# A change to a kernel

A Trainium2 kernel in raw Bass. Each change is traced through the code before it is run; then its result is given, and at the end why.

## The inputs

From the reference program:

~~~python
D_MODEL = 1024
BATCH = 1
SEQ = 256
DEPTH = 1
GRID_W = 64
CTX_LEN = 256
EPS = 1e-6
RET_HEADS = 4
RET_QK_DIM = 256
RET_V_DIM = 512
RET_CHUNK = 128
ATTN_HEADS = 8
ATTN_KV_HEADS = 2
ATTN_HEAD_DIM = 128
Q_BLOCK = 128
ROPE_THETA = 10000.0
N_EXPERTS = 32
TOP_K = 4
EXPERT_FF = 1024
SWIGLU_LIMIT = 7.0
SWIGLU_ALPHA = 1.702
RET_QK_W = RET_HEADS * RET_QK_DIM
RET_V_W = RET_HEADS * RET_V_DIM
ATTN_Q_W = ATTN_HEADS * ATTN_HEAD_DIM
ATTN_KV_W = ATTN_KV_HEADS * ATTN_HEAD_DIM
IN_SIZES = (RET_QK_W, RET_QK_W, RET_V_W, RET_V_W, ATTN_Q_W, ATTN_KV_W, ATTN_KV_W, D_MODEL, D_MODEL)
IN_WIDTH = sum(IN_SIZES)
kernel_name = 'hybrid_retention_gqa_moe_diffusion_block'
_drawn_inputs = setup_inputs
def setup_inputs(seed: int = 0) -> dict:
    key = jax.random.key(seed)
    ks = jax.random.split(key, 24)
    f32 = jnp.float32
    def nrm(k, shape, scale):
        return jax.random.normal(k, shape, f32) * scale
    base = -np.log1p(-2.0 ** (-5.0 - np.arange(RET_HEADS)))
    raw = jnp.asarray(np.log(np.expm1(base)).astype(np.float32))
    return {
        'x': nrm(ks[0], (BATCH, SEQ, D_MODEL), 1.0),
        'c': nrm(ks[1], (BATCH, D_MODEL), 1.0),
        'ctx': nrm(ks[2], (BATCH, CTX_LEN, D_MODEL), 1.0),
        'c_ctx': nrm(ks[3], (D_MODEL,), 1.0),
        'norm1': 1.0 + nrm(ks[4], (DEPTH, D_MODEL), 0.01),
        'norm2': 1.0 + nrm(ks[5], (DEPTH, D_MODEL), 0.01),
        'w_ada': nrm(ks[6], (DEPTH, D_MODEL, 6 * D_MODEL), 0.5 * D_MODEL ** -0.5),
        'b_ada': nrm(ks[7], (DEPTH, 6 * D_MODEL), 0.01),
        'w_in': nrm(ks[8], (DEPTH, D_MODEL, IN_WIDTH), D_MODEL ** -0.5),
        'ret_decay_f': raw + nrm(ks[9], (DEPTH, RET_HEADS), 0.05),
        'ret_decay_b': raw + nrm(ks[10], (DEPTH, RET_HEADS), 0.05),
        'attn_q_norm': 1.0 + nrm(ks[11], (DEPTH, ATTN_HEAD_DIM), 0.01),
        'attn_k_norm': 1.0 + nrm(ks[12], (DEPTH, ATTN_HEAD_DIM), 0.01),
        'w_ret_o': nrm(ks[13], (DEPTH, RET_V_W, D_MODEL), RET_V_W ** -0.5),
        'w_attn_o': nrm(ks[14], (DEPTH, ATTN_Q_W, D_MODEL), ATTN_Q_W ** -0.5),
        'w_out': nrm(ks[15], (DEPTH, D_MODEL, D_MODEL), D_MODEL ** -0.5),
        'w_router': nrm(ks[16], (DEPTH, D_MODEL, N_EXPERTS), D_MODEL ** -0.5),
        'b_router': nrm(ks[17], (DEPTH, N_EXPERTS), 0.01),
        'w_exp_in': nrm(ks[18], (DEPTH, N_EXPERTS, D_MODEL, 2 * EXPERT_FF), D_MODEL ** -0.5),
        'b_exp_in': nrm(ks[19], (DEPTH, N_EXPERTS, 2 * EXPERT_FF), 0.01),
        'w_exp_out': nrm(ks[20], (DEPTH, N_EXPERTS, EXPERT_FF, D_MODEL), EXPERT_FF ** -0.5),
        'b_exp_out': nrm(ks[21], (DEPTH, N_EXPERTS, D_MODEL), 0.01),
    }
def setup_inputs(seed=0):
    import zlib
    import numpy as np
    out = dict(_drawn_inputs(seed))
    spreads = {}
    factors = {'norm1': 7.471,
     'norm2': 3.955,
     'b_ada': 3.001,
     'attn_q_norm': 8.0,
     'attn_k_norm': 8.0,
     'b_router': 21.897,
     'b_exp_in': 21.419,
     'b_exp_out': 64.0}
    for name, (base, spread) in spreads.items():
        noise = np.random.default_rng([zlib.crc32(name.encode()), seed]).standard_normal(out[name].shape)
        drawn = base * np.exp(spread * noise) if base else spread * noise
        out[name] = __import__('jax').numpy.asarray(drawn.astype(out[name].dtype))
    for name, factor in factors.items():
        out[name] = (out[name] * factor).astype(out[name].dtype)
    return out
~~~

## The kernel

This version passes the check below. Parts that the changes do not touch are left out, as marked.

~~~python
import concourse.bass as bass
from concourse import mybir
from contextlib import ExitStack, contextmanager
P = 128
D = 1024
KB = D // P
SEQ = 256
CTX = 256
RH, RQK, RV = 4, 256, 512
AH, AKV, AD = 8, 2, 128
E, FF, TOPK = 32, 1024, 4
CAP = 64
CW = 512
# ... lines 14 to 21 left out
def chunks():
    out = [("ada", c, 0, c * CW) for c in range(4)]
    def w_in(kind, c):
        return (kind, c, 0, IN_COLS[kind] + c * CW)
    out += [w_in("qa", 0), w_in("qa", 1), w_in("ka", 0)]
    for pair in range(2):
# ... lines 28 to 40 stand in the diff
NPRE = 2 * len(CHUNKS)
CHUNK_OF = {c[:2]: n for n, c in enumerate(CHUNKS)}
# ... lines 43 to 49 stand in the diff
    after = {}
    s = 0
    slots = []
    for kind, c, _, _ in CHUNKS:
        if kind in reader:
# ... lines 55 to 59 left out
    def at(n, name, who):
        after.setdefault(n, []).append((name, who))
    first = slots.index(("qr", 0, 2)) + 2
    for u in range(2 * AH):
        n = first + u
        at(n, ("score", u // 2, u % 2), "act")
# ... lines 66 to 72 stand in the diff
        at(v_end, ("rs", h, 1), "dve")
        at(g_end, ("ro", h, 0), "dve")
        at(g_end, ("ro", h, 1), "dve")
        at(g_end + (4 if h == 0 else 3), ("oT", h, 0), "act")
# ... lines 77 to 91 stand in the diff
    plan += [(("h2T", j), "act") for j in range(4)]
    plan += [(("logits",), "dve"), (("rank",), "dve"), (("combT",), "dve")]
    return plan
PLAN = psum_plan()
TILE_AT = {name: n for n, (name, _) in enumerate(PLAN)}
# ... lines 97 to 99 left out
def hybrid_block(nc, x, ctx_in, norm2, w_ada, b_ada, w_in, decay_f, decay_b, q_norm,
# ... lines 101 to 104 left out
    with stack:
        base = -(-nc.sbuf_base // 32) * 32
        size = (nc.sbuf_usable_end - base) // 4 // 8 * 8
        stack.enter_context(nc.sbuf_tensor("slab", [P, (nc.sbuf_usable_end - base) // 4 - 8], f32))
        def at(name, kib, shape, dtype=f32, extra=0):
            n = 1
            for s in shape[1:]:
                n *= s
            assert kib * 1024 + extra + 4 * n <= 4 * size, name
            return nc.alloc_sbuf_tensor_at(name, shape, dtype, offset=base + int(kib * 1024) + extra)
        raw = [at(f"raw{s}", 8 * s, [P, 4, CW]) for s in range(8)]
        wl = [at(f"wl{s}", 8 * s, [P, 4, CW], f32r) for s in range(8)]
        wh = [at(f"wh{s}", 64 + 8 * s, [P, 4, CW], f32r) for s in range(4)]
# ... lines 118 to 120 left out
        F = 132
        rows = at("rows", F, [P, 4, D])
        xT = at("xT", F + 16, [P, KB, 512])
# ... lines 124 to 143 left out
        gate_r = at("gate_r", F + 32, [P, 2, D])
        gate_a = at("gate_a", F + 40, [P, 2, D])
# ... lines 146 to 152 left out
        x1 = at("x1", F + 64, [P, 2, D])
        bc = at("bc", F + 32, [P, 4, D])
        norm2_b = at("norm2_b", 124, [P, D])
        h2 = at("h2", F, [P, 2, D])
        h2T = at("h2T", F + 8, [P, KB, SEQ])
        for s, kib in enumerate((F + 24, F + 32, F + 48, F + 56)):
            raw.append(at(f"raw{8 + s}", kib, [P, 4, CW]))
            wl.append(at(f"wl{8 + s}", kib, [P, 4, CW], f32r))
# ... lines 161 to 167 stand in the diff
        ident2 = at("ident2", 120, [P, CAP], extra=512)
        slot_no = at("slot_no", 120, [P, P], extra=768)
        tri = at("tri", 120, [P, P], extra=1280)
# ... lines 171 to 188 left out
        own_rank = at("own_rank", F + 21, [P, 2, 1], extra=608)
        own_comb = at("own_comb", F + 21, [P, 2, 1], extra=640)
        most = at("most", F + 21, [P, 1], extra=672)
        most_int = at("most_int", F + 21, [P, 1], mybir.dt.int32, extra=704)
        combT = at("combT", F + 22, [E, SEQ])
        junk2 = at("junk2", F, [P, D])
        b1_rows = at("b1_rows", F + 16, [E, 2 * FF])
        b1_cols = at("b1_cols", F + 72, [P, 16, E])
        ident = at("ident", F + 74, [P, P])
        sel = at("sel", F + 74, [5, 2 + P], extra=512)
        stat = at("stat", F + 74, [P, 32], extra=1056)
        logdec = at("logdec", F + 74, [P, 2 * RH], extra=1184)
        lowdec = at("lowdec", F + 74, [P, 2 * RH], extra=1216)
        decin = at("decin", F + 74, [P, 2 * RH], extra=1248)
        cols_in = at("cols_in", F + 40, [P, 3, KB])
        cc = at("cc", F + 40, [P, KB, 2], extra=96)
        scale1 = at("scale1", F + 41, [P, KB, 2])
        shift1 = at("shift1", F + 41, [P, KB, 2], extra=64)
        banks = [stack.enter_context(nc.psum_tensor(f"bank{b}", [P, 512], f32)) for b in range(8)]
        def sem(name):
            return stack.enter_context(nc.semaphore(name))
        raw_in = [sem(f"raw_in{s}") for s in range(12)]
        first_half_used = sem("first_half_used")
        h_ready, l_ready = sem("high_half_ready"), sem("low_half_ready")
        psum_full = sem("psum_full")
        read = {"act": sem("psum_read_by_act"), "dve": sem("psum_read_by_dve")}
# ... lines 215 to 218 left out
        in_norm2 = sem("in_norm2")
        squares = sem("squares_summed")
# ... lines 221 to 227 stand in the diff
        sg_ready = sem("sigmoid_g")
        oH_ready, oL_ready = sem("o_rounded"), sem("o_split")
        y_ready, yH_ready = sem("y_ready"), sem("y_rounded")
        x1_ready, h2_ready = sem("x1_ready"), sem("h2_ready")
# ... lines 232 to 234 left out
        g_full, a_read, o_read = sem("chunk_full"), sem("first_read"), sem("second_read")
# ... lines 236 to 247 left out
        def half_source(n):
            kind, _, row, col = CHUNKS[n // 2]
# ... lines 250 to 252 left out
        FIRST_PASS = 0
# ... lines 254 to 256 left out
        def raw_count(m):
            s = PLACES[m % 12]
            return s, 16 * (BEFORE[s] + m // 12 + 1)
        def chunk_released(n):
            kind, c, _, _ = CHUNKS[n]
            if kind == "ret_o":
                if c % 2 == 0:
                    return half_k_used, c // 2 + 1
                return psum_full, TILE_AT[("ret_o", c // 2, 3)] + 1
            if kind == "ada":
                return psum_full, TILE_AT[("ada", c)] + 1
            if kind in ("attn_o", "out"):
                return psum_full, TILE_AT[(kind, c, 3)] + 1
            return psum_full, TILE_AT[("proj", kind, c, 3)] + 1
        FIRST_TILE = {}
        for n_, (kind, c_, _, _) in enumerate(CHUNKS):
            if kind == "ada":
                FIRST_TILE.setdefault(TILE_AT[("ada", c_)], []).append(n_)
            elif kind == "ret_o":
                FIRST_TILE.setdefault(TILE_AT[("ret_o", c_ // 2, 2)], []).append(n_)
            elif kind in ("attn_o", "out"):
# ... lines 278 to 283 stand in the diff
            eng.wait_ge(psum_full, TILE_AT[name] + 1)
        def was_read(eng, name):
            eng.wait_ge(read[PLAN[TILE_AT[name]][1]], READ_AT[name])
        class Steps:
            def __init__(self, eng, which, start=0):
                self.eng, self.sem, self.n, self.add = eng, chain[which], start, 0
            def link(self, ins):
                self.n += 1
                ins.then_inc(self.sem, 1)
                self.eng.wait_ge(self.sem, self.add + self.n)
# ... lines 294 to 308 left out
        def is_at(i, n):
            return isinstance(i, int) and i == n
        @contextmanager
        def more_passes(eng):
            eng.wait_ge(most_ready, 1)
            count = eng.value_load(most_int[0:1, 0:1], min_val=0, max_val=SEQ)
# ... lines 315 to 319 left out
        def _(sp):
            def load(n):
                if n >= 8:
                    sp.wait_ge(*chunk_released(n // 2 - 4))
                sp.dma_start(raw[n % 8][:], half_source(n)).then_inc(raw_in[n % 8], 16)
# ... lines 325 to 342 left out
            sp.dma_start(decin[:, 0:RH], decay_f[0:1, :].broadcast_to([P, RH])).then_inc(in_decay, 16)
            sp.dma_start(decin[:, RH:2 * RH], decay_b[0:1, :].broadcast_to([P, RH])).then_inc(in_decay, 16)
# ... lines 345 to 347 left out
            for n in range(8, NPRE):
                load(n)
                if n == x1_at:
                    full(sp, ("rT", "kr", 1, 3))
                    sp.dma_start(x1[:], x[0].rearrange("(t p) d -> p t d", p=P)).then_inc(in_x1, 16)
                if n == mod2_at:
                    full(sp, ("oT", RH - 1, 1))
                    sp.wait_ge(read["dve"], READ_AT[("ro", RH - 1, 1)])
                    sp.dma_start(mod2[4:5, :], b_ada[:, 2048:6144]).then_inc(in_mod2, 16)
# ... lines 357 to 362 stand in the diff
                    sp.dma_start(ident2[:], consts[:, C_ID2:C_ID2 + CAP]).then_inc(in_late, 16)
                    sp.dma_start(slot_no[:], consts[:, C_SLOT:C_SLOT + P]).then_inc(in_late, 16)
                    sp.dma_start(tri[:], consts[:, C_TRI:C_TRI + P]).then_inc(in_late, 16)
                    sp.dma_start(br_b[:], b_router[0:1, :].broadcast_to([P, E])).then_inc(in_late, 16)
            def expert_half(m, src, r):
                s, _ = raw_count(m)
                if isinstance(r, int) and m < 12:
                    if s < 8:
                        sp.wait_ge(*chunk_released((NPRE - 8 + (s - NPRE) % 8) // 2))
                    elif s < 10:
                        sp.wait_ge(h2_split, 2)
# ... lines 374 to 380 stand in the diff
                    .rearrange("(k p) n -> p k n", p=P)
            def w2_half(e, j):
                return w2[0, e, 512 * (j % 2):512 * (j % 2) + 512, CW * (j // 2):CW * (j // 2) + CW] \
# ... lines 384 to 395 left out
            sp.dma_start(out[0].rearrange("(t p) d -> p t d", p=P), x1[:]).then_inc(y_out, 16)
            sp.wait_ge(y_out, 16)
        @block.scalar
        def _(act):
            st = Steps(act, "act")
            def split_high(n):
                act.wait_ge(raw_in[n % 8], 16 * (n // 8 + 1))
                if n >= 4:
                    act.wait_ge(*chunk_released(n // 2 - 2))
# ... lines 405 to 410 stand in the diff
                act.wait_ge(var_ready, stds[0])
                act.activation(stat[:, col + n:col + 2 * n], stat[:, col:col + n], ACT.Sqrt).then_inc(std_ready, 1)
# ... lines 413 to 417 left out
            for t in range(4):
                act.activation(xT[:, 2 * t:2 * t + 2, :].rearrange("p a b -> p (a b)"), rows[:, t, :], ACT.Square,
                               accum_out=stat[:, t:t + 1]).then_inc(squares, 1)
            std(0, 4)
            for n, (name, reader) in enumerate(PLAN):
# ... lines 423 to 427 left out
                if name[:2] == ("proj", "vr") and name[3] == 0:
# ... lines 429 to 431 left out
                    act.activation(decay[:, 0:2, :], dist[:], ACT.Exp, scale=logdec[:, h:h + 1],
                                   bias=lowdec[:, h:h + 1]).then_inc(exp_done, 1)
# ... lines 434 to 446 stand in the diff
                    st.link(act.activation(lowdec[:], decin[:], ACT.Abs))
                    st.link(act.activation(lowdec[:], lowdec[:], ACT.Exp, scale=-1.0))
                    act.activation(lowdec[:], lowdec[:], ACT.Ln, bias=1.0).then_inc(dec_abs, 1)
                elif kind == "proj":
                    _, w, c_, t = name
# ... lines 452 to 466 left out
                    elif w == "gr":
                        full(act, name)
                        act.activation(g[:, t - 2, :], bank_of(name)[:], ACT.Sigmoid).then_inc(sg_ready, 1)
# ... lines 470 to 473 left out
                elif kind == "rT":
                    _, w, c_, t = name
# ... lines 476 to 486 left out
                elif kind == "score":
# ... lines 488 to 493 left out
                    done(act.activation(prob[u % 2][:], bank_of(name)[:], ACT.Exp, scale=AD ** -0.5,
                                        bias=stat[:, 24 + u % 2:25 + u % 2], accum_out=stat[:, 26 + u % 2:27 + u % 2]))
                elif kind == "pT":
                    _, h, t = name
# ... lines 498 to 502 left out
                elif kind == "ro":
                    _, h, t = name
                    full(act, name)
                    act.wait_ge(decay_ready, h + 1)
                    act.wait_ge(squares, 4 + 2 * h + t)
                    act.activation(decay2[:], bank_of(name)[:], ACT.Square,
                                   accum_out=stat[:, 16 + t:17 + t]).then_inc(squares, 1)
                    if t == 1:
                        std(16, 2)
                elif kind == "oT":
                    _, h, b = name
# ... lines 514 to 519 left out
                elif kind == "yT":
                    full(act, name)
                    j = name[1]
                    act.activation(yH[:, 2 * j:2 * j + 2, :], bank_of(name)[:].rearrange("p (a b) -> p a b", b=SEQ),
                                   ACT.Copy).then_inc(yH_ready, 1)
                elif kind == "bc":
                    full(act, name)
                    j = name[1]
                    done(act.activation(bc[:, j // 2, (j % 2) * CW:(j % 2 + 1) * CW], bank_of(name)[:], ACT.Copy))
                elif kind == "h2T":
                    full(act, name)
# ... lines 531 to 566 stand in the diff
                    act.activation(xg[:, 4 * k:4 * k + 4, :], banks[6 + k][:].rearrange("p (a b) -> p a b", b=P),
                                   ACT.Copy).then_inc(xg_ready, 1)
            def round_act(i, p, q0, r):
# ... lines 570 to 581 stand in the diff
                    if j < 4:
                        act.wait_ge(g_full, q + 1 + 6 * r)
                        if j == 0 and not (first and is_at(p, FIRST_PASS)):
                            act.wait_ge(t_full, e)
                        act.activation(a_sb[:, j * CW:(j + 1) * CW], banks[4 + q % 2][:], ACT.Copy).then_inc(a_read, 1)
                    if n == 0 and not first:
                        act.wait_ge(clipped, e)
                        act.activation(sig[:], gate[:], ACT.Sigmoid, scale=ALPHA).then_inc(sig_ready, 1)
                    if n == (0 if last else 1) and not first:
# ... lines 591 to 593 left out
                        act.activation(act_hl[:, :, 0:CAP], gate[:].rearrange("p (k c) -> p k c", c=CAP),
                                       ACT.Copy).then_inc(act_high, 1)
# ... lines 596 to 601 left out
        def _(dve):
            st = Steps(dve, "dve")
            def split_low(n):
                dve.wait_ge(h_ready, n + 1)
                dve.tensor_tensor(wl[n % 8][:], raw[n % 8][:], wh[n % 4][:].bitcast(f32), ALU.subtract) \
# ... lines 607 to 617 stand in the diff
                st.link(dve.tensor_tensor(t, t, var, ALU.mult))
                st.link(dve.tensor_scalar(t, t, -0.5, 1.5, ALU.mult, ALU.add))
                st.link(dve.tensor_tensor(r, r, t, ALU.mult))
# ... lines 621 to 629 left out
            def split_h(k):
                dve.wait_ge(h_full, k + 1)
# ... lines 632 to 634 left out
            dve.wait_ge(squares, 4)
            rsqrt(0, 4, D)
            for t in range(4):
                dve.tensor_scalar(rows[:, t, :], rows[:, t, :], stat[:, 4 + t:5 + t], None, ALU.mult).then_inc(normed, 1)
            def rope(r, src, table, heads, width, t):
# ... lines 640 to 645 left out
                for s_ in range(2):
                    for h in range(heads):
                        ins = dve.tensor_tensor(dv[:, h, :, s_, :], sv[:, h, :, 1 - s_, :], tv[:, :, s_, :], ALU.mult)
# ... lines 649 to 652 left out
                last = dve.tensor_tensor(dw, sw, cos, ALU.mult)
                return last, n
            def normalise(h, t):
# ... lines 656 to 660 left out
                dve.tensor_scalar(prob[u % 2][:], prob[u % 2][:], stat[:, 21:22], None, ALU.mult).then_inc(prob_ready, 1)
            for n, (name, reader) in enumerate(PLAN):
                if name[0] == "proj":
                    for later, _ in PLAN[n + 1:]:
                        if later[0] == "proj":
                            break
                        if later[0] == "pT":
                            normalise(later[1], later[2])
                for chunk in FIRST_TILE.get(n, []):
                    if chunk + 1 < len(CHUNKS):
# ... lines 671 to 681 stand in the diff
                    st.link(dve.tensor_tensor(scale1[:], scale1[:],
                                              cols_in[:, 2, :].unsqueeze(2).broadcast_to([P, KB, 2]), ALU.mult))
                    ins = dve.tensor_copy(shift1[:], m[:, 0])
# ... lines 685 to 696 stand in the diff
                    dve.wait_ge(in_decay, 32)
                    dve.wait_ge(dec_abs, 1)
                    st.link(dve.tensor_scalar(logdec[:], decin[:], 0.0, None, ALU.max))
                    st.link(dve.tensor_tensor(logdec[:], logdec[:], lowdec[:], ALU.add))
                    st.link(dve.tensor_scalar(logdec[:], logdec[:], -1.0, None, ALU.mult))
                    st.link(dve.tensor_scalar(lowdec[:], logdec[:], float(CTX), None, ALU.mult))
                    dve.tensor_scalar(decin[:], logdec[:], -1.0, None, ALU.mult).then_inc(dec_ready, 1)
                elif kind == "proj":
                    _, w, c_, t = name
                    if w in ("qa", "ka"):
# ... lines 707 to 722 left out
                        ins = dve.tensor_tensor(qv, qv, gains[:, int(w == "ka"):int(w == "ka") + 1, :]
                                                .broadcast_to([P, heads, AD]), ALU.mult)
                        if t >= 2:
# ... lines 726 to 728 left out
                            ins = dve.tensor_tensor(q[:, 0:nn], q[:, 0:nn], ropes[:, 0:nn], ALU.add)
                        ins.then_inc(roped_ready, 1)
                    elif w in ("qr", "kr"):
# ... lines 732 to 737 left out
                        else:
# ... lines 739 to 741 left out
                            dve.tensor_tensor(roped[r % 2][:], roped[r % 2][:], ropes[:], ALU.add).then_inc(roped_ready, 1)
# ... lines 743 to 797 left out
                elif kind == "out":
# ... lines 799 to 807 left out
                    if col == 1:
                        ins.then_inc(x1_ready, 1)
                    else:
                        st.link(ins)
                elif kind == "logits":
# ... lines 813 to 819 left out
                    for t in range(2):
                        ins = dve.max(out=top[:, t, :], in_=lp[:, t, :])
                        st.link(ins)
                        dve.tensor_scalar(route[:, t:t + 1], top[:, t, 0:1], -1.0, None, ALU.mult).then_inc(neg_top, 1)
# ... lines 824 to 834 left out
                elif kind == "rank":
# ... lines 836 to 839 left out
                    rk = bank_of(name)[:, 0:2 * E].rearrange("p (t e) -> p t e", e=E)
                    done(dve.scalar_tensor_tensor(rank[:], rk, 1.0, chosen[:], ALU.add, ALU.mult))
                    was_read(dve, name)
                    dve.tensor_scalar(rank[:], rank[:], -1.0, None, ALU.add).then_inc(rank_ready, 1)
# ... lines 844 to 850 stand in the diff
                                          oH[:, 4 * j:4 * j + 4, :].bitcast(f32), ALU.subtract).then_inc(oL_ready, 1)
                if name == ("b1", 0):
                    for j in range(2):
# ... lines 854 to 879 stand in the diff
                e = i + E * p
                dve.wait_ge(t_full, e + 1)
                if not (is_at(i, 0) and is_at(p, FIRST_PASS)):
                    dve.wait_ge(act_low, e)
                for part, (dst, bank) in enumerate(((gate, banks[6]), (up, banks[7]))):
                    dve.tensor_tensor(dst[:].rearrange("p (k c) -> p k c", c=CAP),
                                      bank[:].rearrange("p (k c) -> p k c", c=CAP), bias_of(i, part), ALU.add) \
                        .then_inc(t_read, 1)
            def round_dve(i, p, q0, r):
# ... lines 889 to 900 stand in the diff
                        if used:
                            dve.wait_ge(scattered, e - 1)
                        dve.tensor_copy(spreadT[:], banks[6][:, 0:SEQ]).then_inc(tp_read, 1)
                    if n == 5:
                        turned_read(i, p)
                    if j >= 4:
                        dve.wait_ge(g_full, q + 1 + 6 * r)
                        if j == 4 and used:
                            dve.wait_ge(scattered, e - 1)
                        dve.tensor_copy(out2[:, (j - 4) * CW:(j - 3) * CW], banks[4 + q % 2][:]).then_inc(o_read, 1)
# ... lines 911 to 917 left out
            for t in range(2):
                for col in range(2):
                    cols = slice(col * CW, (col + 1) * CW)
                    part = a_sb[:, (2 * t + col) * CW:(2 * t + col + 1) * CW]
                    st.link(dve.tensor_tensor(part, banks[2 * t + col][:], bc[:, 3, cols], ALU.mult))
                    ins = dve.tensor_tensor(x1[:, t, cols], x1[:, t, cols], part, ALU.add)
                    if col:
                        ins.then_inc(out_done, 1)
# ... lines 926 to 928 left out
        def _(pool):
            st = Steps(pool, "pool")
            pool.wait_ge(dec_ready, 1)
            for h in range(RH):
# ... lines 933 to 942 left out
                pool.tensor_tensor(decay[:, 2:4, :], decay[:, 2:4, :], d2, ALU.add).then_inc(exponent, 1)
                pool.wait_ge(exp_done, 3 * h + 3)
                pool.tensor_tensor(decay[:, 0:2, :], decay[:, 0:2, :], d2, ALU.add).then_inc(decay_ready, 1)
# ... lines 946 to 1007 left out
        def _(pe):
# ... lines 1009 to 1038 left out
            for n, (name, reader) in enumerate(PLAN):
# ... lines 1040 to 1125 left out
                elif kind == "ret_o":
# ... lines 1127 to 1131 left out
                    for kh in range(2):
                        for t_ in (2, 3):
                            nm = ("ret_o", col, t_)
                            cols = slice((t_ - 2) * P, (t_ - 1) * P)
# ... lines 1136 to 1142 left out
                            else:
                                emit(bank_of(nm)).then_inc(psum_full, 1)
                elif kind == "attn_o":
                    _, c_, t = name
                    if name == ("attn_o", 0, 2):
                        pe.wait_ge(oL_ready, 6)
                    tile(name, lambda ps: product(ps, aH, aL, CHUNK_OF[("attn_o", c_)], slice((t - 2) * P, (t - 1) * P)))
# ... lines 1150 to 1161 left out
                elif kind == "out":
                    _, c_, t = name
                    if name == ("out", 0, 2):
                        was_read(pe, ("yT", 3))
                    tile(name, lambda ps: product(ps, yH, yL, CHUNK_OF[("out", c_)], slice((t - 2) * P, (t - 1) * P)))
                elif kind == "h2T":
                    j = name[1]
                    pe.wait_ge(h2_ready, 2)
# ... lines 1170 to 1180 stand in the diff
                    tile(name, emit)
                elif kind == "rank":
                    pe.wait_ge(chosen_ready, 1)
                    pe.wait_ge(chain["pool"], 5 * RH + 1 - RH)
# ... lines 1185 to 1189 left out
                        return pe.matmul(ps[:, 2 * E:3 * E], ones[:], chosen[:, 1, :], start=False, stop=True)
                    tile(name, emit)
# ... lines 1192 to 1202 stand in the diff
                    for part, rows_ in enumerate((h2H, h2L)):
                        cols = slice((k % 4) * P + part * CAP, (k % 4) * P + (part + 1) * CAP)
                        for t in range(2):
                            last = pe.matmul(banks[6 + k // 4][:, cols], rows_[:, t, k * P:(k + 1) * P],
                                             onehot[:, t, :], start=t == 0, stop=t == 1)
                last.then_inc(x_full, 1)
            def weights_times(ps, lhs, q, r):
                for k in range(KB):
                    m = 2 * q + k // 4
                    n = NPRE + m
                    if k % 4 == 0:
                        pe.wait_ge(l_ready, n + 1 + 12 * r)
# ... lines 1215 to 1217 left out
                    if k == 3:
                        last.then_inc(first_half_used, 1)
                last.then_inc(g_full, 1)
            def turn_first(e, i):
# ... lines 1222 to 1226 left out
                for b in range(16):
                    ins = pe.matmul(banks[6 + b // 8][:, (b % 8) * CAP:(b % 8 + 1) * CAP],
                                    a_sb[:, b * P:(b + 1) * P], ident2[:], start=True, stop=True)
                ins.then_inc(t_full, 1)
            def scatter(e, stop=False):
                pe.wait_ge(o_read, 2 * e + 2)
                pe.wait_ge(tp_read, e + 1)
                for t in range(2):
                    for col in range(2):
                        ins = pe.matmul(banks[2 * t + col][:], spreadT[:, t * P:(t + 1) * P],
                                        out2[:, col * CW:(col + 1) * CW], start=False, stop=stop,
                                        skip_group_check=True)
                ins.then_inc(scattered, 1)
            def round_pe(i, p, q0, r):
                e = i + E * p
                first, last = is_at(i, 0), is_at(i, E)
                begun = not (first and is_at(p, FIRST_PASS))
                if first:
# ... lines 1245 to 1250 stand in the diff
                    if last:
                        pe.wait_ge(o_read, 2 * (e - 2) + 1 + n)
# ... lines 1253 to 1256 left out
                    elif begun:
                        pe.wait_ge(o_read, (2 * e if first else 2 * (e - 1)) - 1 + j)
                    if j == 0:
                        pe.wait_ge(xg_ready, 2 * e + 2)
# ... lines 1261 to 1267 stand in the diff
                        pe.wait_ge(t_read, 2 * e)
                        for t in range(2):
                            ins = pe.transpose(banks[6][:, t * P:(t + 1) * P], spread[:, t, :], ident[:])
                        ins.then_inc(tp_full, 1)
# ... lines 1272 to 1299 left out
    for at, width in ((C_ROPER, RQK), (C_ROPEA, AD)):
# ... lines 1301 to 1320 left out
def kernel(**inputs):
# ... lines 1322 to 1326 left out
    for name, a in arrays.items():
        args.append(nc.dram_tensor(name, a.shape, mybir.dt.from_np(a.dtype), kind="ExternalInput").ap())
    args.append(nc.dram_tensor("out_0", (1, SEQ, D), mybir.dt.float32, kind="ExternalOutput").ap())
# ... lines 1330 to 1332 left out
~~~

## The check

Each version is built for the chip and then run in the instruction-level simulator with its race detector on. The run must end, and the outputs must be finite and agree with the reference within bounds. A version can fail by a data race, a semaphore race, a deadlock, NaN or inf, wrong values, a read of memory that it has not written, or a refusal by the build. The simulator fills memory that was never written with NaN and refuses most reads of bytes that still belong to an earlier tile. The race detector takes semaphore waits and drains, with what follows from them, as order. Queue order serves between TensorE's matmuls and transposes, except in the row-tile case below; on another engine it does not order a compute instruction's write after an earlier compute instruction's read, whatever the distance. It also counts as data races, when nothing orders them, two engines on one PSUM bank and 32-partition quadrant, reads included; two matmuls from different row tiles of one tiling mode into one bank and quadrant; and two Pool instructions in which different Q7 cores both read or both write the same 16 partitions, the cores being counted from each operand's start partition. A wait on an engine's compute instruction covers its earlier compute instructions. Most reads of SBUF or PSUM bytes last written under another tensor's name are refused, padding included.

## Change 1, to the kernel above

~~~diff
--- before.py
+++ after.py
@@ -28,13 +28,13 @@
         out += [w_in("qr", pair), w_in("kr", pair)]
         for h in (2 * pair, 2 * pair + 1):
             out += [w_in("vr", h), w_in("gr", h)]
-    out += [w_in("gate_r", 0), w_in("gate_r", 1), w_in("gate_a", 0), w_in("gate_a", 1)]
-    for n in range(2):
-        out += [("ada", c, 0, c * CW) for c in (4 + 2 * n, 5 + 2 * n)]
-        out += [("ret_o", 2 * n + kh, kh * D, n * CW) for kh in range(2)]
-    for n in range(2):
-        out += [("ada", c, 0, c * CW) for c in (8 + 2 * n, 9 + 2 * n)]
-        out += [("attn_o", n, 0, n * CW)]
+    def ada(c):
+        return ("ada", c, 0, c * CW)
+    out += [w_in("gate_r", 0), w_in("gate_r", 1), ada(4), w_in("gate_a", 0), ada(5), w_in("gate_a", 1), ada(6)]
+    for col in range(2):
+        out += [("ret_o", 2 * col + kh, kh * D, col * CW) for kh in range(2)]
+        out += [ada(7 + 2 * col)] + ([ada(8)] if col == 0 else [])
+    out += [("attn_o", 0, 0, 0), ada(10), ("attn_o", 1, 0, CW), ada(11)]
     out += [("out", c, 0, c * CW) for c in range(2)]
     return out
 CHUNKS = chunks()
@@ -43,7 +43,7 @@
 TILES_OF = {"qr": (2, 3), "kr": (0, 1, 2, 3), "vr": (0, 1, 2, 3), "gr": (2, 3), "qa": (2, 3),
             "ka": (0, 1, 2, 3), "gate_r": (2, 3), "gate_a": (2, 3)}
 def psum_plan():
-    plan = [(("xT", k), "dve") for k in range(KB)]
+    plan = [(("xT", k), "act" if k % 2 else "dve") for k in range(KB)]
     plan += [(("ada", c), "act") for c in range(4)] + [(("cols",), "dve")]
     reader = {"qr": "dve", "kr": "dve", "vr": "act", "gr": "dve", "qa": "act", "ka": "act",
               "gate_r": "act", "gate_a": "act"}
@@ -66,7 +66,8 @@
         at(n + 2, ("pT", u // 2, u % 2), "act")
         if u % 2:
             at(n + 3, ("av", u // 2), "dve")
-    done = {}
+    def name_after(kind, c, t):
+        return {("gate_r", 1, 3): ("ada", 4), ("gate_a", 0, 3): ("ada", 5), ("gate_a", 1, 3): ("ada", 6)}.get((kind, c, t))
     for h in range(RH):
         v_end, g_end = slots.index(("vr", h, 3)), slots.index(("gr", h, 3))
         at(v_end, ("rs", h, 0), "dve")
@@ -77,15 +78,18 @@
         at(g_end + (4 if h == 0 else 3), ("oT", h, 1), "act")
     for n, (kind, c, t) in enumerate(slots):
         plan.append((("proj", kind, c, t), reader[kind]))
-        order = {"rT": -1, "av": 0, "pT": 1, "score": 3}
+        if name_after(kind, c, t) is not None:
+            after.setdefault(n, []).append((name_after(kind, c, t), "act"))
+        order = {"ada": 9, "rT": -1, "av": 0, "pT": 1, "score": 3}
         plan += sorted(after.get(n, []), key=lambda x: order.get(x[0][0], 4))
-    for n in range(2):
-        plan += [(("ada", c), "act") for c in (4 + 2 * n, 5 + 2 * n)]
-        plan += [(("ret_o", n, t), "dve") for t in (2, 3)]
-    plan += [(("b1", 0), "act")]
-    for n in range(2):
-        plan += [(("ada", c), "act") for c in (8 + 2 * n, 9 + 2 * n)]
-        plan += [(("attn_o", n, t), "dve") for t in (2, 3)]
+    plan += [(("ret_o", 0, t), "dve") for t in (2, 3)]
+    plan += [(("ada", 7), "act"), (("ada", 8), "act")]
+    plan += [(("ret_o", 1, t), "dve") for t in (2, 3)]
+    plan += [(("b1", 0), "act"), (("ada", 9), "act")]
+    plan += [(("attn_o", 0, t), "dve") for t in (2, 3)]
+    plan += [(("ada", 10), "act")]
+    plan += [(("attn_o", 1, t), "dve") for t in (2, 3)]
+    plan += [(("ada", 11), "act")]
     plan += [(("yT", j), "dve") for j in range(4)]
     plan += [(("bc", j), "act") for j in range(8)]
     plan += [(("out", c, t), "dve") for c in range(2) for t in (2, 3)]
@@ -161,7 +165,7 @@
         h2H = at("h2H", 96, [P, 2, D], f32r)
         h2L = at("h2L", 104, [P, 2, D], f32r)
         xg = at("xg", 112, [P, KB, P], f32r)
-        b2_sb = at("b2_sb", 112, [E, D])
+        b2_sb = at("b2_sb", 128, [E, D])
         act_hl = at("act_hl", 116, [P, KB, P], f32r)
         wr_sb = at("wr_sb", 116, [P, KB, E])
         onehot = at("onehot", 120, [P, 2, CAP], f32r)
@@ -221,7 +225,7 @@
         var_ready, std_ready = sem("var_ready"), sem("std_ready")
         normed, silu_ready, sigm = sem("rows_normed"), sem("silu_c_ready"), sem("sigmoid_of_c")
         mods_ready, h_rounded, h_split = sem("mods_ready"), sem("h_rounded"), sem("h_split")
-        h_full = sem("h_modulated")
+        h_full, hc_full = sem("h_modulated"), sem("context_modulated")
         roped_ready, neg_max, prob_ready = sem("roped_ready"), sem("neg_max"), sem("prob_ready")
         exponent, exp_done, decay_ready = sem("exponent_ready"), sem("decay_exps"), sem("decay_ready")
         dec_abs, dec_ready = sem("softplus_parts"), sem("log_decay_ready")
@@ -278,6 +282,7 @@
                 FIRST_TILE.setdefault(TILE_AT[(kind, c_, 2)], []).append(n_)
             else:
                 FIRST_TILE.setdefault(TILE_AT[("proj", kind, c_, TILES_OF[kind][0])], []).append(n_)
+        FIRST_TILE[0] = FIRST_TILE.pop(TILE_AT[("ada", 0)])
         def bank_of(name):
             return banks[TILE_AT[name] % 8]
         def full(eng, name):
@@ -357,6 +362,7 @@
                     sp.dma_start(b1_rows[:], b1[0]).then_inc(in_b1, 16)
                 if n == late_at:
                     full(sp, ("ret_o", 1, 3))
+                    full(sp, ("ada", 11))
                     sp.dma_start(norm2_b[:], norm2[0:1, :].broadcast_to([P, D])).then_inc(in_norm2, 16)
                     sp.dma_start(b2_sb[:], b2[0]).then_inc(in_late, 16)
                     sp.dma_start(wr_sb[:], w_router[0].rearrange("(k p) e -> p k e", p=P)).then_inc(in_late, 16)
@@ -374,7 +380,7 @@
                     elif s == 10:
                         full(sp, ("bc", 7))
                 else:
-                    sp.wait_ge(g_full, m // 2 - 5 + 6 * r)
+                    sp.wait_ge(g_full if m % 2 else first_half_used, m // 2 - 5 + 6 * r)
                 sp.dma_start(raw[s][:], src).then_inc(raw_in[s], 16)
             def w1_half(e, j):
                 return w1[0, e, 512 * (j % 2):512 * (j % 2) + 512, CW * (j // 2):CW * (j // 2) + CW] \
@@ -405,6 +411,16 @@
                 act.activation(wh[n % 4][:], raw[n % 8][:], ACT.Copy).then_inc(h_ready, 1)
             def done(ins):
                 ins.then_inc(read["act"], 1)
+            def expert_split(q, p, r):
+                for m in (2 * q, 2 * q + 1):
+                    s, count = raw_count(m)
+                    act.wait_ge(raw_in[s], count + 16 * r)
+                    if is_at(p, FIRST_PASS) and q < 2:
+                        act.wait_ge(*chunk_released(len(CHUNKS) - 2 + q))
+                    else:
+                        act.wait_ge(g_full if m % 2 else first_half_used, q - 1 + 6 * r)
+                    n = NPRE + m
+                    act.activation(wh[n % 4][:], raw[s][:], ACT.Copy).then_inc(h_ready, 1)
             stds = [0]
             def std(col, n):
                 stds[0] += 1
@@ -434,13 +450,22 @@
                     act.activation(decay2[:].rearrange("p (a b) -> p a b", b=SEQ), dist[:], ACT.Exp,
                                    scale=decin[:, RH + h:RH + h + 1],
                                    bias=lowdec[:, RH + h:RH + h + 1]).then_inc(exp_done, 1)
-                if kind == "ada":
+                if kind == "xT" and reader == "act":
+                    full(act, name)
+                    done(act.activation(xT[:, name[1], :], bank_of(name)[:], ACT.Copy))
+                elif kind == "ada":
                     j = name[1]
                     dst = mod1[0:4, j * CW:(j + 1) * CW] if j < 4 else mod2[0:4, (j - 4) * CW:(j - 3) * CW]
                     full(act, name)
                     done(act.activation(dst, bank_of(name)[0:4, :], ACT.Copy))
                 elif kind == "cols":
+                    was_read(act, name)
+                    was_read(act, ("xT", KB - 2))
+                    was_read(act, ("xT", KB - 1))
                     for k in range(KB):
+                        act.activation(xT[:, k, 0:CTX], xT[:, k, 0:CTX], ACT.Identity, scale=scale1[:, k, 1:2],
+                                       bias=shift1[:, k, 1:2]).then_inc(hc_full, 1)
+                        act.wait_ge(hc_full, k + 1)
                         act.wait_ge(h_full, k + 1)
                         act.activation(hH[:, k, :], xT[:, k, :], ACT.Copy).then_inc(h_rounded, 1)
                     act.wait_ge(in_decay, 32)
@@ -531,36 +556,31 @@
                     j = name[1]
                     done(act.activation(h2T[:, 2 * j:2 * j + 2, :], bank_of(name)[:].rearrange("p (a b) -> p a b", b=SEQ),
                                         ACT.Copy))
-                if name == ("ada", 4):
+                if name == ("proj", "gate_a", 1, 3):
                     for j in range(4):
                         act.activation(oH[:, 4 * j:4 * j + 4, :], oT[:, 4 * j:4 * j + 4, :], ACT.Copy).then_inc(oH_ready, 1)
                 if name == ("b1", 0):
                     act.wait_ge(oL_ready, 4)
                     for j in range(2):
                         act.activation(aH[:, 4 * j:4 * j + 4, :], oaT[:, 4 * j:4 * j + 4, :], ACT.Copy).then_inc(oH_ready, 1)
-                if name == ("out", 1, 3):
-                    for t in range(2):
-                        act.wait_ge(x1_ready, t + 1)
-                        act.wait_ge(squares, 4 + 2 * RH + t)
-                        act.activation(junk2[:], x1[:, t, :], ACT.Square, accum_out=stat[:, t:t + 1]).then_inc(squares, 1)
-                    std(0, 2)
+                if name == ("out", 0, 3):
+                    expert_split(0, FIRST_PASS, 0)
+                if name[:2] == ("out", 1):
+                    t = name[2] - 2
+                    act.wait_ge(x1_ready, t + 1)
+                    act.wait_ge(squares, 4 + 2 * RH + t)
+                    act.activation(junk2[:], x1[:, t, :], ACT.Square, accum_out=stat[:, 2 * t:2 * t + 1]) \
+                        .then_inc(squares, 1)
+                    std(2 * t, 1)
+                if name == ("h2T", 3):
                     for t in range(2):
                         act.wait_ge(h2_ready, t + 1)
                         act.activation(h2H[:, t, :], h2[:, t, :], ACT.Copy).then_inc(h2_rounded, 1)
+                    expert_split(1, FIRST_PASS, 0)
                 if name == ("logits",):
                     for t in range(2):
                         act.wait_ge(neg_top, t + 1)
                         act.activation(comb[:, t, :], lp[:, t, 0:E], ACT.Exp, bias=route[:, t:t + 1]).then_inc(expl, 1)
-            def expert_split(q, p, r):
-                for m in (2 * q, 2 * q + 1):
-                    s, count = raw_count(m)
-                    act.wait_ge(raw_in[s], count + 16 * r)
-                    if is_at(p, FIRST_PASS) and q < 2:
-                        act.wait_ge(*chunk_released(len(CHUNKS) - 2 + q))
-                    else:
-                        act.wait_ge(g_full if m % 2 else first_half_used, q - 1 + 6 * r)
-                    n = NPRE + m
-                    act.activation(wh[n % 4][:], raw[s][:], ACT.Copy).then_inc(h_ready, 1)
             def gather_read(e):
                 act.wait_ge(x_full, e + 1)
                 for k in range(2):
@@ -570,12 +590,13 @@
                 e = i + E * p
                 first, last = is_at(i, 0), is_at(i, E)
                 if first:
-                    expert_split(0, p, r)
+                    if not is_at(p, FIRST_PASS):
+                        expert_split(0, p, r)
                     gather_read(e)
                 jobs = (4, 5) if last else (0, 1, 2, 3) if first else range(6)
                 for n, j in enumerate(jobs):
                     q = q0 + n
-                    if not (last and j == 5):
+                    if not (last and j == 5 or first and n == 0 and is_at(p, FIRST_PASS)):
                         expert_split(q + 1, p, r)
                     if n == 4 and not is_at(i, E - 1):
                         gather_read(e + 1)
@@ -607,11 +628,19 @@
                     .then_inc(l_ready, 1)
             def done(ins):
                 ins.then_inc(read["dve"], 1)
+            def expert_split(q, r):
+                for m in (2 * q, 2 * q + 1):
+                    s, _ = raw_count(m)
+                    n = NPRE + m
+                    dve.wait_ge(h_ready, n + 1 + 12 * r)
+                    dve.tensor_tensor(wl[s][:], raw[s][:], wh[n % 4][:].bitcast(f32), ALU.subtract).then_inc(l_ready, 1)
             calls = [0]
-            def rsqrt(col, n, count):
+            def rsqrt(col, n, count, meanwhile=None):
                 calls[0] += 1
                 var, r, t = stat[:, col:col + n], stat[:, col + n:col + 2 * n], stat[:, 28:28 + n]
                 dve.tensor_scalar(var, var, 1.0 / count, EPS, ALU.mult, ALU.add).then_inc(var_ready, 1)
+                if meanwhile is not None:
+                    st.link(meanwhile())
                 dve.wait_ge(std_ready, calls[0])
                 st.link(dve.reciprocal(r, r))
                 st.link(dve.tensor_tensor(t, r, r, ALU.mult))
@@ -671,11 +700,12 @@
                         split_low(2 * chunk + 2)
                         split_low(2 * chunk + 3)
                 kind = name[0]
-                if kind == "xT":
+                if kind == "xT" and reader == "dve":
                     full(dve, name)
                     done(dve.tensor_copy(xT[:, name[1], :], bank_of(name)[:]))
                 elif kind == "cols":
                     full(dve, name)
+                    was_read(dve, ("xT", KB - 2))
                     was_read(dve, ("xT", KB - 1))
                     m = bank_of(name)[:, 0:32].rearrange("p (a k s) -> p a k s", a=2, s=2)
                     st.link(dve.tensor_scalar(scale1[:], m[:, 1], 1.0, None, ALU.add))
@@ -685,12 +715,8 @@
                     done(ins)
                     was_read(dve, name)
                     for k in range(KB):
-                        for s_, cols in ((1, slice(0, CTX)), (0, slice(CTX, CTX + SEQ))):
-                            ins = dve.tensor_scalar(xT[:, k, cols], xT[:, k, cols], scale1[:, k, s_:s_ + 1],
-                                                    shift1[:, k, s_:s_ + 1], ALU.mult, ALU.add)
-                            if s_:
-                                st.link(ins)
-                        ins.then_inc(h_full, 1)
+                        dve.tensor_scalar(xT[:, k, CTX:], xT[:, k, CTX:], scale1[:, k, 0:1], shift1[:, k, 0:1],
+                                          ALU.mult, ALU.add).then_inc(h_full, 1)
                         if k:
                             split_h(k - 1)
                     split_h(KB - 1)
@@ -844,7 +870,7 @@
                 elif kind == "combT":
                     full(dve, name)
                     done(dve.tensor_copy(combT[:], bank_of(name)[0:E, 0:SEQ]))
-                if name == ("ada", 4):
+                if name == ("proj", "gate_a", 1, 3):
                     for j in range(4):
                         dve.wait_ge(oH_ready, j + 1)
                         dve.tensor_tensor(oL[:, 4 * j:4 * j + 4, :], oT[:, 4 * j:4 * j + 4, :],
@@ -854,26 +880,25 @@
                         dve.wait_ge(oH_ready, 5 + j)
                         dve.tensor_tensor(aL[:, 4 * j:4 * j + 4, :], oaT[:, 4 * j:4 * j + 4, :],
                                           aH[:, 4 * j:4 * j + 4, :].bitcast(f32), ALU.subtract).then_inc(oL_ready, 1)
-                if name == ("out", 1, 3):
+                if name == ("bc", 7):
                     dve.wait_ge(in_norm2, 16)
                     was_read(dve, ("bc", 7))
                     st.link(dve.scalar_tensor_tensor(bc[:, 2, :], bc[:, 2, :], 1.0, norm2_b[:], ALU.add, ALU.mult))
-                    dve.wait_ge(squares, 4 + 2 * RH + 2)
-                    rsqrt(0, 2, D)
-                    for t in range(2):
-                        st.link(dve.scalar_tensor_tensor(h2[:, t, :], x1[:, t, :], stat[:, 2 + t:3 + t], bc[:, 2, :],
-                                                         ALU.mult, ALU.mult))
-                        dve.tensor_tensor(h2[:, t, :], h2[:, t, :], bc[:, 1, :], ALU.add).then_inc(h2_ready, 1)
+                if name == ("out", 0, 3):
+                    expert_split(0, 0)
+                if name[:2] == ("out", 1):
+                    t = name[2] - 2
+                    dve.wait_ge(x1_ready, t + 1)
+                    dve.wait_ge(squares, 4 + 2 * RH + t + 1)
+                    rsqrt(2 * t, 1, D, lambda: dve.tensor_tensor(h2[:, t, :], x1[:, t, :], bc[:, 2, :], ALU.mult))
+                    dve.scalar_tensor_tensor(h2[:, t, :], h2[:, t, :], stat[:, 2 * t + 1:2 * t + 2], bc[:, 1, :],
+                                             ALU.mult, ALU.add).then_inc(h2_ready, 1)
+                if name == ("h2T", 3):
                     for t in range(2):
                         dve.wait_ge(h2_rounded, t + 1)
                         dve.tensor_tensor(h2L[:, t, :], h2[:, t, :], h2H[:, t, :].bitcast(f32), ALU.subtract) \
                             .then_inc(h2_split, 1)
-            def expert_split(q, r):
-                for m in (2 * q, 2 * q + 1):
-                    s, _ = raw_count(m)
-                    n = NPRE + m
-                    dve.wait_ge(h_ready, n + 1 + 12 * r)
-                    dve.tensor_tensor(wl[s][:], raw[s][:], wh[n % 4][:].bitcast(f32), ALU.subtract).then_inc(l_ready, 1)
+                    expert_split(1, 0)
             def bias_of(i, block):
                 return b1_cols[:, 8 * block:8 * block + 8, bass.ds(i, 1)].broadcast_to([P, 8, CAP])
             def turned_read(i, p):
@@ -889,12 +914,12 @@
                 e = i + E * p
                 first, last = is_at(i, 0), is_at(i, E)
                 used = not (is_at(i, 1) and is_at(p, FIRST_PASS))
-                if first:
+                if first and not is_at(p, FIRST_PASS):
                     expert_split(0, r)
                 jobs = (4, 5) if last else (0, 1, 2, 3) if first else range(6)
                 for n, j in enumerate(jobs):
                     q = q0 + n
-                    if not (last and j == 5):
+                    if not (last and j == 5 or first and n == 0 and is_at(p, FIRST_PASS)):
                         expert_split(q + 1, r)
                     if n == (1 if last else 2) and not first:
                         dve.wait_ge(tp_full, e)
@@ -1170,11 +1195,12 @@
                     tile(name, lambda ps: turn(ps, [h2[:, t, (2 * j + k) * P:(2 * j + k + 1) * P]
                                                     for k in range(2) for t in range(2)]))
                 elif kind == "logits":
-                    was_read(pe, ("h2T", 3))
                     pe.wait_ge(in_late, 96)
                     def emit(ps):
                         for t in range(2):
                             for k in range(KB):
+                                if t == 0 and k % 2 == 0:
+                                    was_read(pe, ("h2T", k // 2))
                                 last = pe.matmul(ps[:, t * E:(t + 1) * E], h2T[:, k, t * P:(t + 1) * P], wr_sb[:, k, :],
                                                  start=k == 0, stop=k == KB - 1)
                         return last
@@ -1192,11 +1218,12 @@
                 elif kind == "combT":
                     pe.wait_ge(comb_ready, 1)
                     tile(name, lambda ps: turn(ps, [comb[:, t, :] for t in range(2)]))
-            was_read(pe, ("combT",))
-            for t in range(2):
-                for col in range(2):
-                    pe.matmul(banks[2 * t + col][:], combT[:, t * P:(t + 1) * P], b2_sb[:, col * CW:(col + 1) * CW],
-                              start=True, stop=False, skip_group_check=True)
+            def output_bias():
+                was_read(pe, ("combT",))
+                for t in range(2):
+                    for col in range(2):
+                        pe.matmul(banks[2 * t + col][:], combT[:, t * P:(t + 1) * P], b2_sb[:, col * CW:(col + 1) * CW],
+                                  start=True, stop=False, skip_group_check=True)
             def gather(e):
                 pe.wait_ge(onehot_ready, 2 * e + 2)
                 for k in range(KB):
@@ -1245,6 +1272,8 @@
                     if begun:
                         pe.wait_ge(tp_read, e)
                     gather(e)
+                if last:
+                    scatter(e - 2)
                 jobs = (4, 5) if last else (0, 1, 2, 3) if first else range(6)
                 for n, j in enumerate(jobs):
                     q = q0 + n
@@ -1261,7 +1290,9 @@
                     if j == 4:
                         pe.wait_ge(act_low, e)
                     weights_times(banks[4 + q % 2], xg if j < 4 else act_hl, q, r)
-                    if n == 0 and not first and not is_at(i, 1):
+                    if n == 0 and first and not begun:
+                        output_bias()
+                    if n == 0 and not first and not last and not is_at(i, 1):
                         scatter(e - 2)
                     if n == 1 and not first:
                         pe.wait_ge(spread_ready, 2 * e)
~~~

### Trace

1. Hunks in order.
- `chunks()` and `psum_plan()`: "ada" 4 to 11 are spread among the gates, "ret_o" and "attn_o"; odd xT tiles go to ACT.
- `b2_sb` moves from 112 to 128 KiB; `hc_full` is a new semaphore; `FIRST_TILE[0]` takes ada 0's chunk; the late loads also wait for ada 11.
- SP's expert halves with even m wait on `first_half_used`.
- ACT and DVE: `expert_split` is defined earlier, with q 0 called after ("out", 0, 3) and q 1 after ("h2T", 3).
- "cols": ACT modulates the context columns of xT, DVE the rest.
- The oH/oL split moves to ("proj", "gate_a", 1, 3).
- Norm 2 goes per row tile: Square into `junk2`, `std(2t, 1)`, `rsqrt` with `meanwhile`, `h2`.
- PE: "logits" waits per h2T tile; the output bias becomes `output_bias()` inside round 0; the last `scatter(e - 2)` moves up.

2. Plan size. The same eight "ada" tiles appear: 4, 5, 6 after gate slots, 7, 8, 9, 10, 11 in the tail. ret_o gives 4, b1 1, attn_o 4. The number of tiles is unchanged, so the later bank numbers stay as they were. Order within ret_o: ada 7 and ada 8 follow ret_o 0 in both the chunk list and the plan. These agree.

3. xT on ACT. Does a reader of xT know that ACT wrote odd tiles? DVE's "cols" waits for `("xT", KB - 2)` and `("xT", KB - 1)`, tiles 6 (DVE) and 7 (ACT). ACT waits for both, and for the cols tile. A wait on tile 7 covers ACT's tiles 1, 3, 5. For k = 0, ACT rewrites `xT[:, 0, 0:CTX]` with `hc_full` 1, waits for 1, then for `h_full` 1, and rounds into hH. The column ranges 0:256 and 256:512 are disjoint. For k = 7 it waits for 8 and 8. scale1 is linked before the shift1 copy that carries `done`, so both are complete. This closes.

4. `b2_sb`: [32, 1024] fp32 is 4 KiB, 128 to 132 KiB, ending at F = 132. norm2_b holds 124 to 128. xg at 112 to 116 no longer overlaps it, which the later use after `gather` needs. The former occupant of 128 to 132 sits in left-out lines; the wait for ada 11 precedes the load. Nothing printed contradicts it.

5. Early `expert_split(0)`. ACT waits for `raw_in` and `chunk_released(len(CHUNKS) - 2)`, the chunk of ("out", 0), whose count is `TILE_AT[("out", 0, 3)] + 1`; it is called after that tile, so there is no cycle. DVE takes h_ready NPRE+1 and NPRE+2. For q = 1 the chunk is ("out", 1), called after h2T 3. In round 0 both engines skip q 0 and the n = 0 call for q 1, so each split runs once. The counts hold.

6. Norm 2. The addresses first: `junk2 = at("junk2", F, [P, D])` covers 132 to 136 KiB, and `h2 = at("h2", F, [P, 2, D])` covers 132 to 140 KiB. So junk2 is exactly the bytes of `h2[:, 0, :]`. Formerly both Squares ran before any norm-2 write of h2, because DVE waited for `squares` 4 + 2*RH + 2 = 14 first.

7. The new order by hand, t = 0 at ("out", 1, 2). DVE produces x1 row tile 0, x1_ready 1. ACT waits for x1_ready 1 and squares 12, writes junk2, squares 13, then `std(0, 1)`. DVE waits for squares 13, runs `rsqrt(0, 1, D, ...)`, whose `meanwhile` writes `h2[:, 0, :]` = x1 * bc, and then the `scalar_tensor_tensor` finishes `h2[:, 0, :]` with h2_ready 1.

8. t = 1 at ("out", 1, 3). DVE, after the code of step 7 in its program, adds into x1 row tile 1 and gives x1_ready 2. ACT waits for x1_ready 2 and squares 13, then runs `act.activation(junk2[:], x1[:, t, :], ACT.Square, ...)`. Does this Square land after h2 row tile 0 is finished? x1_ready 2 comes from a later DVE instruction than the h2 write, and a wait on it covers the earlier ones. So the Square always overwrites the finished `h2[:, 0, :]` with squares of x1. The write is ordered; it is no race.

9. Who rewrites those bytes? DVE at t = 1 writes `h2[:, 1, :]` only, 136 to 140 KiB, then h2_ready 2. PE's "h2T" waits `h2_ready, 2` and transposes `h2[:, t, ...]` for t in 0, 1. The t = 0 operand is last written under the name junk2. The chain squares 14, DVE, h2_ready 2, PE orders the Square before that read. ACT's own copy of `h2[:, 0, :]` into h2H would meet the same bytes, and such a read is refused. Even unrefused, the values would be squares of x1.

10. stat columns: `std(0, 1)` writes column 1 and `std(2, 1)` column 3; the sums lie in 0 and 2, the scratch t in 28. DVE links r, and column 1 is read before column 3 matters. Nothing collides here.

11. Output bias. `was_read(pe, ("combT",))` now follows `gather(0)` and `weights_times(banks[4], ...)`. The question is whether combT's tile lies in bank 4 to 7 and whether DVE has read it before PE writes there, since l_ready for q 0 no longer follows combT. The rT tiles and the Pool code that raises `onehot_ready` are left out, so the bank and order are not settled by printed lines. It is in any case later than step 9.

12. Last scatter. It waits for `o_read` 2(e-2)+2 and `tp_read` e-1, and now stands before jobs 4 and 5 of the last round; the later call is guarded by `not last`, so each expert is scattered once.

13. Weighing: the junk2 overwrite of step 8 occurs on every schedule, is ordered by semaphores, and is met by the later reads of `h2[:, 0, :]`. The bank question of step 11 is only possible and comes later. The forecast is a refused read of `h2[:, 0, :]`, bytes last written as junk2.

Verdict before the run: it reads memory that it has not written, or goes out of bounds (chance of passing: 4 in 100).

### Result

The version read memory that it had not written, or went out of bounds.

~~~text
RuntimeError: Attempt to read data for sbuf tensor h2_108 (id: 66) accessed memory that's potentially conflicting with
  - junk2_151 (line 118, 
~~~

## Trying a fix

Steps 8 and 9 found this fault: the message's `h2_108` is the tensor read and `junk2_151` the conflicting name, on the 4 KiB from F; the message is cut after line 118. Writing each Square into `h2[:, t, :]` leaves row tile 0 alone and uses bytes DVE overwrites next.

~~~diff
--- before.py
+++ after.py
@@ -570,5 +570,5 @@
                     act.wait_ge(x1_ready, t + 1)
                     act.wait_ge(squares, 4 + 2 * RH + t)
-                    act.activation(junk2[:], x1[:, t, :], ACT.Square, accum_out=stat[:, 2 * t:2 * t + 1]) \
+                    act.activation(h2[:, t, :], x1[:, t, :], ACT.Square, accum_out=stat[:, 2 * t:2 * t + 1]) \
                         .then_inc(squares, 1)
                     std(2 * t, 1)
~~~

The t = 0 Square keeps its old bytes; the t = 1 Square goes to 136 to 140 KiB after `x1_ready` 2, and DVE rewrites them only after `squares` 14. An earlier tensor there is likely finished by then. No count or space changes. The main risk is the doubt that step 11 left open: whether DVE has read combT's bank before PE writes it in round 0. Chance of passing: 66 in 100.

The patched version passed the check.

The pass confirms that keeping the second Square off the finished row tile removes the refused read; the patched version was not run on a chip. This is a cure: no wait is added, the work per row tile stays, and nothing is given up. That the earlier tensor at 136 to 140 KiB was finished was a guess at left-out lines. The declaration of `junk2` now has no printed use and could go if no left-out line uses it.

## Why change 1 failed

The deciding rule is the check's: most reads of SBUF or PSUM bytes last written under another tensor's name are refused. In the kernel before the change, DVE waited for `4 + 2 * RH + 2` = 14 squares before any norm-2 write of h2, so both Squares were over by then. By the code a chip would be harmed as well: semaphores place the Square before the transpose, which would read squares of x1 as row tile 0. That was not run.

The trace in hindsight. Steps 6 to 9 decided it: the shared start at 132 KiB, then the second Square landing after the first row tile was finished.

Steps 4 and 11 met left-out lines, the former occupant of 128 to 132 KiB and the bank of combT's tile, and step 11 left its doubt open. The failing result does not settle these. The patched version keeps the lines that step 11 doubts and passes, so the simulator raised no fault there; about a chip that settles nothing.

To carry over. When a change turns a two-phase loop, all scratch writes and then all results, into one pass per row tile, compare the byte ranges of the scratch and the result: the scratch write of the second trip may land on the finished result of the first.
